# Start step of the attention items in the interleaved attention and gated-linear-attention block

A Trainium2 kernel in raw Bass, reviewed for correctness before it was run.

## The reference

~~~python
import jax, jax.numpy as jnp
from jax import lax
import numpy as np
D_MODEL = 1024
BATCH = 1
SEQ = 512
DEPTH = 2
ALPHA = (2 * DEPTH) ** 0.25
BETA = (8 * DEPTH) ** -0.25
LN_EPS = 1e-5
A_HEADS = 8
A_HEAD_DIM = 64
IDX_HEADS = 8
IDX_DIM = 64
TOPK_MAX = 256
Q_BLOCK = 128
G_HEADS = 4
G_DK = 128
G_DV = 128
G_RANK = 16
G_TAU = 16.0
G_CHUNK = 64
M_INNER = 2 * D_MODEL
M_HEADS = 4
M_DH = M_INNER // M_HEADS
M_CONV = 4
M_QKV_BLOCK = 4
M_CHUNK = 64
D_FF = 4 * D_MODEL
A_WIDTH = A_HEADS * A_HEAD_DIM
G_WIDTH = G_HEADS * G_DV
EVEN_SPLITS = (A_HEADS * A_HEAD_DIM, A_HEAD_DIM, A_HEAD_DIM,
               IDX_HEADS * IDX_DIM, IDX_DIM, IDX_HEADS,
               G_HEADS * G_DK, G_HEADS * G_DK, G_HEADS * G_DV, G_HEADS * G_DV, G_RANK)
EVEN_COLS = sum(EVEN_SPLITS)
kernel_name = "hybrid_dsa_gla_mlstm_deepnorm"
def layer_norm(x, g, b):
    xf = x.astype(jnp.float32)
    mu = jnp.mean(xf, axis=-1, keepdims=True)
    var = jnp.mean(jnp.square(xf - mu), axis=-1, keepdims=True)
    return ((xf - mu) * lax.rsqrt(var + LN_EPS) * g + b).astype(x.dtype)
def head_norm(x, g):
    xf = x.astype(jnp.float32)
    mu = jnp.mean(xf, axis=-1, keepdims=True)
    var = jnp.mean(jnp.square(xf - mu), axis=-1, keepdims=True)
    return (xf - mu) * lax.rsqrt(var + LN_EPS) * g
def to_chunks(t, L):
    B, H, S = t.shape[:3]
    return jnp.moveaxis(t.reshape(B, H, S // L, L, *t.shape[3:]), 2, 0)
def from_chunks(t):
    t = jnp.moveaxis(t, 0, 2)
    B, H, NC, L = t.shape[:4]
    return t.reshape(B, H, NC * L, *t.shape[4:])
def dsa_attention(q, k, v, qi, ki, wi):
    B, S = q.shape[:2]
    topk = min(TOPK_MAX, S // 4)
    nb = S // Q_BLOCK
    key_pos = jnp.arange(S)
    def block(args):
        qb, qib, wib, start = args
        qpos = start + jnp.arange(Q_BLOCK)
        causal = key_pos[None, :] <= qpos[:, None]
        logits = jnp.einsum('bqhd,bsd->bqhs', qib, ki) * IDX_DIM ** -0.5
        score = jnp.einsum('bqh,bqhs->bqs', wib * IDX_HEADS ** -0.5, jax.nn.relu(logits))
        score = jnp.where(causal[None], score.astype(jnp.float32), -jnp.inf)
        _, idx = lax.top_k(score, topk)
        valid = idx <= qpos[None, :, None]
        kg = jax.vmap(lambda kk, ii: kk[ii])(k, idx)
        vg = jax.vmap(lambda vv, ii: vv[ii])(v, idx)
        s = jnp.einsum('bqhd,bqkd->bqhk', qb, kg).astype(jnp.float32) * A_HEAD_DIM ** -0.5
        s = jnp.where(valid[:, :, None, :], s, -jnp.inf)
        p = jax.nn.softmax(s, axis=-1).astype(vg.dtype)
        return jnp.einsum('bqhk,bqkd->bqhd', p, vg)
    def blocks(t):
        return jnp.moveaxis(t.reshape(B, nb, Q_BLOCK, *t.shape[2:]), 1, 0)
    starts = jnp.arange(nb) * Q_BLOCK
    out = lax.map(block, (blocks(q), blocks(qi), blocks(wi), starts))
    return jnp.moveaxis(out, 0, 1).reshape(B, S, A_HEADS * A_HEAD_DIM)
def gla_chunked(q, k, v, log_a):
    B, H = q.shape[:2]
    tri = jnp.tril(jnp.ones((G_CHUNK, G_CHUNK), bool))
    def step(state, inp):
        qc, kc, vc, ac = inp
        bcum = jnp.cumsum(ac, axis=2)
        o_inter = jnp.einsum('bhld,bhde->bhle', qc * jnp.exp(bcum), state)
        diff = bcum[:, :, :, None, :] - bcum[:, :, None, :, :]
        diff = jnp.where(tri[None, None, :, :, None], diff, -jnp.inf)
        att = jnp.einsum('bhtd,bhsd,bhtsd->bhts', qc, kc, jnp.exp(diff))
        o_intra = jnp.einsum('bhts,bhse->bhte', att, vc)
        g = bcum[:, :, -1]
        kd = kc * jnp.exp(g[:, :, None, :] - bcum)
        state = jnp.exp(g)[..., None] * state + jnp.einsum('bhsd,bhse->bhde', kd, vc)
        return state, o_inter + o_intra
    s0 = jnp.zeros((B, H, G_DK, G_DV), jnp.float32)
    _, o = lax.scan(step, s0, (to_chunks(q, G_CHUNK), to_chunks(k, G_CHUNK),
                               to_chunks(v, G_CHUNK), to_chunks(log_a, G_CHUNK)))
    return from_chunks(o)
def mlstm_chunked(q, k, v, li, lf):
    B, H = q.shape[:2]
    tri = jnp.tril(jnp.ones((M_CHUNK, M_CHUNK), bool))
    def step(carry, inp):
        C, n, m = carry
        qc, kc, vc, lic, lfc = inp
        b = jnp.cumsum(lfc, axis=-1)
        D = b[..., :, None] - b[..., None, :] + lic[..., None, :]
        D = jnp.where(tri, D, -jnp.inf)
        inter = b + m[..., None]
        m_t = jnp.maximum(inter, jnp.max(D, axis=-1))
        w_inter = jnp.exp(inter - m_t)
        P = jnp.exp(D - m_t[..., None]) * jnp.einsum('bhtd,bhsd->bhts', qc, kc)
        num = w_inter[..., None] * jnp.einsum('bhtd,bhde->bhte', qc, C) + jnp.einsum('bhts,bhse->bhte', P, vc)
        den = w_inter * jnp.einsum('bhtd,bhd->bht', qc, n) + jnp.sum(P, axis=-1)
        h = num / jnp.maximum(jnp.abs(den), jnp.exp(-m_t))[..., None]
        g = b[..., -1]
        d_end = g[..., None] - b + lic
        m_new = jnp.maximum(g + m, jnp.max(d_end, axis=-1))
        wk = jnp.exp(d_end - m_new[..., None])
        decay = jnp.exp(g + m - m_new)
        C = decay[..., None, None] * C + jnp.einsum('bhs,bhsd,bhse->bhde', wk, kc, vc)
        n = decay[..., None] * n + jnp.einsum('bhs,bhsd->bhd', wk, kc)
        return (C, n, m_new), h
    init = (jnp.zeros((B, H, M_DH, M_DH), jnp.float32), jnp.zeros((B, H, M_DH), jnp.float32),
            jnp.zeros((B, H), jnp.float32))
    _, h = lax.scan(step, init, (to_chunks(q, M_CHUNK), to_chunks(k, M_CHUNK), to_chunks(v, M_CHUNK),
                                 to_chunks(li, M_CHUNK), to_chunks(lf, M_CHUNK)))
    return from_chunks(h)
def causal_conv(x, w):
    return lax.conv_general_dilated(x, w[:, None, :].astype(x.dtype), window_strides=(1,),
                                    padding=[(w.shape[0] - 1, 0)],
                                    dimension_numbers=('NWC', 'WIO', 'NWC'),
                                    feature_group_count=x.shape[-1])
def even_mixer(x, w_in, g_w2, g_b2, g_norm, w_out):
    B, S, _ = x.shape
    split_idx = np.cumsum(EVEN_SPLITS)[:-1].tolist()
    (a_q, a_k, a_v, i_q, i_k, i_w,
     g_q, g_k, g_v, g_r, g_lr) = jnp.split(x @ w_in, split_idx, axis=-1)
    a_out = dsa_attention(a_q.reshape(B, S, A_HEADS, A_HEAD_DIM), a_k, a_v,
                          i_q.reshape(B, S, IDX_HEADS, IDX_DIM), i_k, i_w)
    log_a = jax.nn.log_sigmoid((g_lr @ g_w2 + g_b2).astype(jnp.float32)) / G_TAU
    def heads(t, d):
        return t.reshape(B, S, G_HEADS, d).transpose(0, 2, 1, 3).astype(jnp.float32)
    o = gla_chunked(heads(g_q, G_DK) * G_DK ** -0.5, heads(g_k, G_DK), heads(g_v, G_DV), heads(log_a, G_DK))
    o = head_norm(o.transpose(0, 2, 1, 3), g_norm).reshape(B, S, G_WIDTH).astype(x.dtype)
    o = o * jax.nn.silu(g_r)
    return jnp.concatenate([a_out, o], axis=-1) @ w_out
def odd_mixer(x, w_in, conv_w, conv_b, w_q, w_k, w_v, w_gate, b_gate, skip, norm_g, w_out):
    B, S, _ = x.shape
    x_m, o_pre = jnp.split(x @ w_in, 2, axis=-1)
    x_c = jax.nn.silu(causal_conv(x_m, conv_w) + conv_b)
    def blockdiag(t, w):
        t = t.reshape(B, S, M_INNER // M_QKV_BLOCK, M_QKV_BLOCK)
        return jnp.einsum('bsnd,nde->bsne', t, w).reshape(B, S, M_INNER)
    q = blockdiag(x_c, w_q)
    k = blockdiag(x_c, w_k)
    v = blockdiag(x_m, w_v)
    gates = (jnp.concatenate([q, k, v], axis=-1) @ w_gate + b_gate).astype(jnp.float32)
    i_pre, f_pre = jnp.split(gates.transpose(0, 2, 1), 2, axis=1)
    def heads(t):
        return t.reshape(B, S, M_HEADS, M_DH).transpose(0, 2, 1, 3).astype(jnp.float32)
    h = mlstm_chunked(heads(q), heads(k) * M_DH ** -0.5, heads(v), i_pre, jax.nn.log_sigmoid(f_pre))
    h = h.transpose(0, 2, 1, 3) * jax.nn.sigmoid(o_pre.astype(jnp.float32)).reshape(B, S, M_HEADS, M_DH)
    y = head_norm(h, norm_g).reshape(B, S, M_INNER) + skip * x_c.astype(jnp.float32)
    return y.astype(x.dtype) @ w_out
def sqrelu_mlp(x, w1, w2):
    h = jax.nn.relu(x @ w1)
    return (h * h) @ w2
def setup_inputs(seed: int = 0) -> dict:
    key = jax.random.key(seed)
    ks = iter(jax.random.split(key, 32))
    def nrm(shape, scale):
        return jax.random.normal(next(ks), shape, jnp.float32) * scale
    NE = (DEPTH + 1) // 2
    NO = DEPTH // 2
    nblk = M_INNER // M_QKV_BLOCK
    f_bias = jnp.linspace(3.0, 6.0, M_HEADS, dtype=jnp.float32)[None, :] + nrm((NO, M_HEADS), 0.01)
    i_bias = nrm((NO, M_HEADS), 0.1)
    return {
        "x": nrm((BATCH, SEQ, D_MODEL), 1.0),
        "ev_w_in": nrm((NE, D_MODEL, EVEN_COLS), D_MODEL ** -0.5),
        "ev_g_w2": nrm((NE, G_RANK, G_HEADS * G_DK), G_RANK ** -0.5),
        "ev_g_b2": nrm((NE, G_HEADS * G_DK), 0.1),
        "ev_g_norm": 1.0 + nrm((NE, G_HEADS, G_DV), 0.02),
        "ev_w_out": nrm((NE, A_WIDTH + G_WIDTH, D_MODEL), (A_WIDTH + G_WIDTH) ** -0.5 * BETA),
        "od_w_in": nrm((NO, D_MODEL, 2 * M_INNER), D_MODEL ** -0.5),
        "od_conv_w": nrm((NO, M_CONV, M_INNER), M_CONV ** -0.5),
        "od_conv_b": nrm((NO, M_INNER), 0.02),
        "od_w_q": nrm((NO, nblk, M_QKV_BLOCK, M_QKV_BLOCK), M_QKV_BLOCK ** -0.5),
        "od_w_k": nrm((NO, nblk, M_QKV_BLOCK, M_QKV_BLOCK), M_QKV_BLOCK ** -0.5),
        "od_w_v": nrm((NO, nblk, M_QKV_BLOCK, M_QKV_BLOCK), M_QKV_BLOCK ** -0.5),
        "od_w_gate": nrm((NO, 3 * M_INNER, 2 * M_HEADS), (3 * M_INNER) ** -0.5),
        "od_b_gate": jnp.concatenate([i_bias, f_bias], axis=-1),
        "od_skip": 1.0 + nrm((NO, M_INNER), 0.02),
        "od_norm": 1.0 + nrm((NO, M_HEADS, M_DH), 0.02),
        "od_w_out": nrm((NO, M_INNER, D_MODEL), M_INNER ** -0.5 * BETA),
        "ln1_g": 1.0 + nrm((DEPTH, D_MODEL), 0.02),
        "ln1_b": nrm((DEPTH, D_MODEL), 0.02),
        "ln2_g": 1.0 + nrm((DEPTH, D_MODEL), 0.02),
        "ln2_b": nrm((DEPTH, D_MODEL), 0.02),
        "mlp_w1": nrm((DEPTH, D_MODEL, D_FF), D_MODEL ** -0.5),
        "mlp_w2": nrm((DEPTH, D_FF, D_MODEL), D_FF ** -0.5 * BETA),
    }
def reference(x, ev_w_in, ev_g_w2, ev_g_b2, ev_g_norm, ev_w_out,
              od_w_in, od_conv_w, od_conv_b, od_w_q, od_w_k, od_w_v, od_w_gate, od_b_gate,
              od_skip, od_norm, od_w_out,
              ln1_g, ln1_b, ln2_g, ln2_b, mlp_w1, mlp_w2):
    for l in range(DEPTH):
        j = l // 2
        if l % 2 == 0:
            h = even_mixer(x, ev_w_in[j], ev_g_w2[j], ev_g_b2[j], ev_g_norm[j], ev_w_out[j])
        else:
            h = odd_mixer(x, od_w_in[j], od_conv_w[j], od_conv_b[j], od_w_q[j], od_w_k[j], od_w_v[j],
                          od_w_gate[j], od_b_gate[j], od_skip[j], od_norm[j], od_w_out[j])
        x = layer_norm(ALPHA * x + h, ln1_g[l], ln1_b[l])
        x = layer_norm(ALPHA * x + sqrelu_mlp(x, mlp_w1[l], mlp_w2[l]), ln2_g[l], ln2_b[l])
    return x
_drawn_inputs = setup_inputs
def setup_inputs(seed=0):
    import zlib
    import numpy as np
    out = dict(_drawn_inputs(seed))
    spreads = {}
    factors = {'ev_g_w2': 3.042,
     'ev_g_b2': 7.019,
     'ev_g_norm': 8.0,
     'od_conv_b': 4.598,
     'od_skip': 8.0,
     'od_norm': 8.0}
    for name, (base, spread) in spreads.items():
        noise = np.random.default_rng([zlib.crc32(name.encode()), seed]).standard_normal(out[name].shape)
        drawn = base * np.exp(spread * noise) if base else spread * noise
        out[name] = __import__('jax').numpy.asarray(drawn.astype(out[name].dtype))
    for name, factor in factors.items():
        out[name] = (out[name] * factor).astype(out[name].dtype)
    return out
~~~

## The kernel before

This version passed the check below.

Parts that the change does not touch are left out, as marked.

~~~python
from contextlib import ExitStack
import concourse.bass as bass
from concourse import mybir
F32 = mybir.dt.float32
F32R = mybir.dt.float32r
U32 = mybir.dt.uint32
ALU = mybir.AluOpType
ACT = mybir.ActivationFunctionType
AX = mybir.AxisListType
P = 128
SLOTS = 8
WIDE = 512
NEG = -3.0e38
MASKED = -1.0e30
LN_EPS = 1e-5
A_HEADS, A_DIM, TOPK = 8, 64, 128
G_HEADS, G_DIM, G_RANK, G_TAU = 4, 128, 16, 16.0
M_HEADS, M_CONV, M_BLK = 4, 4, 4
def hybrid_trunk(nc, x, ev_w_in, ev_g_w2, ev_g_b2, ev_g_norm, ev_w_out, od_w_in, od_conv_w, od_conv_b,
                 od_w_q, od_w_k, od_w_v, od_w_gate, od_b_gate, od_skip, od_norm, od_w_out,
                 ln1_g, ln1_b, ln2_g, ln2_b, mlp_w1, mlp_w2, out):
    _, S, D = x.shape
    T = S // P
    KD = D // P
    DEPTH = ln1_g.shape[0]
    ALPHA = (2 * DEPTH) ** 0.25
    FF = mlp_w1.shape[2]
    CH = FF // WIDE
    INNER = od_w_out.shape[1]
    DH = INNER // M_HEADS
    CT = DH // P
    assert (S, D, KD, T, DH) == (512, 1024, SLOTS, 4, WIDE)
    AQ, AK, AV = 0, 512, 576
    IQ, IK, IW = 640, 1152, 1216
    GQ, GK, GV, GR, GLR = 1224, 1736, 2248, 2760, 3272
# ... lines 36 to 45 left out
    LAPS = [column_lap(w_in, IQ, 512), small_lap, column_lap(w_in, AQ, 512), column_lap(w_in, GQ, 512),
            column_lap(w_in, GK, 512), column_lap(w_in, GR, 512), column_lap(w_in, GV, 512),
            column_lap(ev_w_out[0], 0, WIDE), column_lap(ev_w_out[0], WIDE, WIDE)]
    L_IQ, L_SMALL, L_AQ, L_GQ, L_GK, L_GR, L_GV, L_WO = range(8)
    WIDTHS = {L_SMALL: P + 96 + G_RANK}
# ... lines 51 to 59 left out
    L_XM = len(LAPS)
    for h in range(M_HEADS):
        LAPS.append(column_lap(od_w_in[0], h * WIDE, WIDE))
    L_GATE, L_PROJ = {}, {}
# ... lines 64 to 71 left out
    N_LAPS = len(LAPS)
    top = ExitStack()
    def sem(name):
        return top.enter_context(nc.semaphore(name))
    def sbuf(scope, name, shape, dt=F32):
        return scope.enter_context(nc.sbuf_tensor(name, shape, dt))
    with top:
# ... lines 79 to 89 left out
        ps = top.enter_context(nc.psum_tensor("ps", [P, 8, WIDE], F32))
# ... lines 91 to 228 left out
        HEAD_KS, TAIL_KS = range(0, 1), range(1, SLOTS)
# ... lines 230 to 406 left out
        ITEMS = [(b, h) for b in range(1, T) for h in range(A_HEADS)]
        ROUNDS = TOPK // 8
        EARLY_ROUNDS = ROUNDS // 2
        def topk_round(dve, step, b, r):
            n = (b + 1) * P
            src = score[:, b - 1, 0:n] if r == 0 else left[:, 0:n]
            step(dve.max(best8[:], src))
            step(dve.match_replace(out=left[:, 0:n], in_to_replace=best8[:], in_values=src, imm_value=NEG))
        def topk_mask(dve, b):
            n = (b + 1) * P
            dve.tensor_scalar(key_mask[:, b, 0:n], left[:, 0:n], NEG / 3, MASKED, ALU.is_gt,
                              ALU.mult).then_inc(chosen, 1)
        def causal_select(pool, ap, fill):
            return pool.affine_select(out=ap, in_=ap, compare_op=ALU.is_ge, fill=fill, base=0,
                                      pattern=[[-1, P]], channel_multiplier=1)
        O_IQ, O_SMALL, O_TURNED, O_AQ, O_GQ, O_GK, O_GR, O_GV = 4, 8, 10, 14, 18, 22, 26, 30
        loga = relu_buf[:]
        with nc.Block() as block:
            @block.sync
            def _(sp):
                for lap in range(L_IQ + 1, L_WO + 2):
                    load_lap(sp, lap)
            @block.tensor
            def _(pe):
                pe.wait_ge(xp_lo, n_xp[0])
                lap_T(pe, L_IQ, full_banks(0))
                lap_T(pe, L_SMALL, [(ps[:, 4, :], 0, P), (ps[0:96 + G_RANK, 5, :], P, 96 + G_RANK)])
                pe.wait_ge(proj_out, O_IQ)
                lap_T(pe, L_AQ, full_banks(0))
                pe.wait_ge(proj_out, O_SMALL)
                for t in range(T):
                    pe.transpose(ps[:, 6, 8 * t:8 * t + 8], iwT[:, t * P:(t + 1) * P], ident[64:72, 64:72])
                for t in range(T):
                    mm = pe.transpose(ps[:, 6, 64 + 64 * t:128 + 64 * t], avT[:, t * P:(t + 1) * P],
                                      ident[64:P, 64:P])
                mm.then_inc(small_turned, 1)
                pe.wait_ge(keys_doubled, 32)
                pe.wait_ge(proj_out, O_TURNED)
                for u, (b, h) in enumerate(ITEMS):
                    if u >= 4:
                        pe.wait_ge(relu_done, u - 3)
                    r = slice(64 * (h % 2), 64 * (h % 2) + 64)
                    pe.matmul(ps[:, 4 + u % 4, 0:(b + 1) * P], iqT[r, h // 2, b * P:(b + 1) * P],
                              ikT[r, 0:(b + 1) * P], start=True, stop=True).then_inc(logits_done, 1)
                pe.wait_ge(params, 32)
                pe.wait_ge(relu_done, len(ITEMS))
                for c in range(T):
                    pe.matmul(ps[:, 4 + c, :], lrT[:, c * P:(c + 1) * P], g_w2, start=True, stop=True).then_inc(gate_mm, 1)
                pe.wait_ge(proj_out, O_AQ)
                lap_T(pe, L_GQ, full_banks(0))
                pe.wait_ge(loga_done, T)
                for h in range(G_HEADS):
                    for c in range(T):
                        mm = pe.matmul(ps[:, 4 + h, c * P:(c + 1) * P], loga[:, c, h * P:(h + 1) * P],
                                       tri_tau[:], start=True, stop=True)
                    mm.then_inc(cum_done, 1)
                pe.wait_ge(b_ready, G_HEADS)
                lap_T(pe, L_GK, full_banks(4))
                pe.wait_ge(proj_out, O_GQ)
                lap_N(pe, L_GR, 0)
                pe.wait_ge(proj_out, O_GK)
                lap_N(pe, L_GV, 4)
            @block.scalar
            def _(act):
                def copy_out(dst, src, scale=1.0):
                    act.activation(dst, src, ACT.Copy, scale=scale).then_inc(proj_out, 1)
                def copy_banks(dst, bank0, scale=1.0):
                    for j in range(4):
                        copy_out(dst[:, j, :], ps[:, bank0 + j, :], scale)
                round_lap(act, L_IQ, TAIL_KS)
                for t in range(T):
                    act.mul(resid[:, t, :], resid[:, t, :], ALPHA)
                round_lap(act, L_SMALL)
                act.wait_ge(w_used, lap_done(L_IQ))
                copy_banks(iqT, 0)
                round_lap(act, L_AQ)
                act.wait_ge(w_used, lap_done(L_SMALL))
                copy_out(akT[0:64, :], ps[0:64, 4, :])
                copy_out(avT, ps[64:P, 4, :])
                copy_out(ikT[0:64, :], ps[0:64, 5, :])
                act.wait_ge(lr_ones, 1)
                copy_out(misc[64:96 + G_RANK, :], ps[64:96 + G_RANK, 5, :])
                act.wait_ge(proj_out, O_SMALL)
                act.dma_start(ikT[64:128, :], ikT[0:64, :]).then_inc(keys_doubled, 16)
                act.dma_start(akT[64:128, :], akT[0:64, :]).then_inc(keys_doubled, 16)
                round_lap(act, L_GQ)
                act.wait_ge(small_turned, 1)
                copy_out(iw[:].rearrange("p t h -> p (t h)"), ps[:, 6, 0:8 * T], A_HEADS ** -0.5)
                copy_out(av[:].rearrange("p t d -> p (t d)"), ps[:, 6, 64:64 + 64 * T])
                act.wait_ge(w_used, lap_done(L_AQ))
                copy_banks(aqT, 0)
                for u, (b, h) in enumerate(ITEMS):
                    act.wait_ge(logits_done, u + 1)
                    if u >= 4:
                        act.wait_ge(score_added, u - 3)
                    act.activation(relu_buf[:, u % 4, 0:(b + 1) * P], ps[:, 4 + u % 4, 0:(b + 1) * P], ACT.Relu,
                                   scale=A_DIM ** -0.5).then_inc(relu_done, 1)
                step = stepper(act, "act", act_step)
                act.wait_ge(score_added, len(ITEMS))
                for c in range(T):
                    act.wait_ge(gate_mm, c + 1)
                    ins = act.activation(loga[:, c, :], ps[:, 4 + c, :], ACT.Abs)
                step(ins)
                step(act.activation(loga, loga, ACT.Exp, scale=-1.0))
                act.activation(loga, loga, ACT.Ln, bias=1.0).then_inc(ln_done, 1)
                round_lap(act, L_GK)
                for h in range(G_HEADS):
                    act.wait_ge(cum_done, h + 1)
                    act.activation(bcum[:, h, :], ps[:, 4 + h, :], ACT.Copy).then_inc(b_ready, 1)
                act.wait_ge(w_used, lap_done(L_GQ))
                copy_banks(gqT, 0, G_DIM ** -0.5)
                round_lap(act, L_GR)
                act.wait_ge(w_used, lap_done(L_GK))
                copy_banks(gkT, 4)
                round_lap(act, L_GV)
                act.wait_ge(w_used, lap_done(L_GR))
                for t in range(T):
                    act.activation(gr[:, t, :], ps[:, t, :], ACT.Silu).then_inc(proj_out, 1)
                round_lap(act, L_WO)
            @block.vector
            def _(dve):
                step = stepper(dve, "dve", dve_step)
                dve.memset(lrT, 1.0).then_inc(lr_ones, 1)
                split_lap(dve, L_IQ, TAIL_KS)
                split_lap(dve, L_SMALL)
                split_lap(dve, L_AQ)
                split_lap(dve, L_GQ)
                dve.wait_ge(proj_out, O_TURNED)
                for u, (b, h) in enumerate(ITEMS):
                    n = (b + 1) * P
                    dve.wait_ge(relu_done, u + 1)
                    if h == 0:
                        ins = dve.tensor_scalar(score[:, b - 1, 0:n], relu_buf[:, u % 4, 0:n], iw[:, b, 0:1], None,
                                                ALU.mult)
                    else:
                        dve.wait_ge(score_added, u)
                        ins = dve.scalar_tensor_tensor(out=score[:, b - 1, 0:n], in0=relu_buf[:, u % 4, 0:n],
                                                       scalar=iw[:, b, h:h + 1], in1=score[:, b - 1, 0:n],
                                                       op0=ALU.mult, op1=ALU.add)
                    ins.then_inc(score_added, 1)
                dve.wait_ge(ln_done, 1)
                for c in range(T):
                    dve.scalar_tensor_tensor(out=loga[:, c, :], in0=ps[:, 4 + c, :], scalar=0.0, in1=loga[:, c, :],
                                             op0=ALU.min, op1=ALU.subtract).then_inc(loga_done, 1)
                tiles = [(lap, k) for lap in range(L_GK, L_WO + 1) for k in range(SLOTS)]
                for b in range(1, T):
                    dve.wait_ge(causal_done, b)
                    for r in range(ROUNDS if b < T - 1 else EARLY_ROUNDS):
                        topk_round(dve, step, b, r)
                        if tiles and r % 5 != 0:
                            split_tile(dve, *tiles.pop(0))
                    if b < T - 1:
                        topk_mask(dve, b)
                for lap, k in tiles:
                    split_tile(dve, lap, k)
            @block.gpsimd
            def _(pool):
                step = stepper(pool, "pool", pool_step)
                def causal(ap, fill):
                    return causal_select(pool, ap, fill)
                step(pool.memset(key_mask[:, 0, 0:P], 0.0))
                causal(key_mask[:, 0, 0:P], MASKED).then_inc(mask_ready, 1)
                for b in range(1, T):
                    pool.wait_ge(score_added, b * A_HEADS)
                    causal(score[:, b - 1, b * P:(b + 1) * P], NEG).then_inc(causal_done, 1)
                for b in range(1, T - 1):
                    pool.wait_ge(chosen, b)
                    causal(key_mask[:, b, b * P:(b + 1) * P], MASKED).then_inc(mask_ready, 1)
        idx.close()
        mix = ExitStack()
        s_neg = sbuf(mix, "s_neg", [P, 2, S])
        prob = sbuf(mix, "prob", [P, 2, S])
        probT = sbuf(mix, "probT", [P, 2, S])
        min_neg = sbuf(mix, "min_neg", [P, T * A_HEADS])
        row_sum = sbuf(mix, "row_sum", [P, T * A_HEADS])
        row_inv = sbuf(mix, "row_inv", [P, T * A_HEADS])
        q_exp = x_space[:, 0:4, :]
        ebcum = x_space[:, 4:8, :]
        diff = x_space[:, 8:12, :]
        expd = diff
        k_lev = x_space[:, 12:14, :]
        q_lev = x_space[:, 14:15, :].rearrange("p o (n q) -> p (o n) q", n=2)
        k_end = k_lev[:, (8 - 1) % 2, :]
        k_endT = sbuf(mix, "k_endT", [P, 3 * P])
        attT = sbuf(mix, "attT", [P, 2, S])
        state = sbuf(mix, "state", [P, 2, 3, G_DIM])
        g_norm = sbuf(mix, "g_norm", [P, WIDE])
        g_stat = sbuf(mix, "g_stat", [P, T, 6])
        g_mv = sbuf(mix, "g_mv", [P, T, G_HEADS, 2])
        s_done, s_masked, exp_done = sem("s_done"), sem("s_masked"), sem("exp_done")
        pt_done, pt_out, pv_done, o_out = sem("pt_done"), sem("pt_out"), sem("pv_done"), sem("o_out")
        eb_ready, qe_ready = sem("eb_ready"), sem("qe_ready")
        diff_ready, expd_ready, lev_ready = sem("diff_ready"), sem("expd_ready"), sem("lev_ready")
        lev_mm, lev_kept = sem("lev_mm"), sem("lev_kept")
        kend_turned, kend_out = sem("kend_turned"), sem("kend_out")
        su_mm, s_ready, o_mm = sem("su_mm"), sem("s_ready"), sem("o_mm")
        sg_ready, o_gated, var_ready, std_ready = sem("sg_ready"), sem("o_gated"), sem("var_ready"), sem("std_ready")
        g_norm_landed, attT_zero = sem("g_norm_landed"), sem("attT_zero")
        QH = [(b, h) for b in range(T) for h in range(A_HEADS)]
        LEV = 8
        N_LEV = G_HEADS * LEV
        EXP_B, Q_EXP = 4, 6
        FIRST = 3
        FIRST_ITEM = 6
        AHEAD = 3
        STEPS = range(max(FIRST + N_LEV + 6, FIRST_ITEM + len(QH) + 2))
        ROUND_STEPS = (0, 1, 2, 3, 4, 6, 8, 10)
        MASK_LEVEL = 12
        assert len(ROUND_STEPS) == ROUNDS - EARLY_ROUNDS
        def item_at(step, ahead=0):
            i = step - FIRST_ITEM + ahead
            return i if 0 <= i < len(QH) else None
        def level_at(step, ahead=0):
            n = step - FIRST + ahead
            return n if 0 <= n < N_LEV else None
        def head_after(step, steps):
            h, lev = divmod(step - FIRST - steps, LEV)
            return h if lev == LEV - 1 and 0 <= h < G_HEADS else None
        def blocks_of(ap, half):
            return ap.rearrange("p (b j) -> p b j", j=2 * half)
        with nc.Block() as block:
            @block.sync
            def _(sp):
                sp.dma_start(g_norm[:], ev_g_norm[0:1].rearrange("o h d -> o (h d)").broadcast_to([P, WIDE])
                             ).then_inc(g_norm_landed, 16)
            @block.tensor
            def _(pe):
                def scores(i):
                    b, h = QH[i]
                    r = slice(64 * (h % 2), 64 * (h % 2) + 64)
                    if i == 0:
                        pe.wait_ge(proj_out, O_GV)
                    if i >= 2:
                        pe.wait_ge(s_masked, i - 1)
                    pe.matmul(ps[:, 4 + i % 2, 0:(b + 1) * P], aqT[r, h // 2, b * P:(b + 1) * P], akT[r, 0:(b + 1) * P],
                              start=True, stop=True).then_inc(s_done, 1)
                def turn(i):
                    b, h = QH[i]
                    pe.wait_ge(exp_done, i + 1)
                    if i >= 1:
                        pe.wait_ge(pt_out, i)
                    for kt in range(b + 1):
                        mm = pe.transpose(ps[:, 6, kt * P:(kt + 1) * P], prob[:, i % 2, kt * P:(kt + 1) * P], ident[:])
                    mm.then_inc(pt_done, 1)
                def values(i):
                    b, h = QH[i]
                    pe.wait_ge(pt_out, i + 1)
                    if b >= 1 and h == 0:
                        pe.wait_ge(o_out, b)
                    for kt in range(b + 1):
                        mm = pe.matmul(ps[:, 7, h * A_DIM:(h + 1) * A_DIM], probT[:, i % 2, kt * P:(kt + 1) * P],
                                       av[:, kt, :], start=(kt == 0), stop=(kt == b))
                    mm.then_inc(pv_done, 1)
                def level(n):
                    h, lev = divmod(n, LEV)
                    pe.wait_ge(lev_ready, n + 1)
                    if n >= 2:
                        pe.wait_ge(lev_kept, n - 1)
                    for c in range(T):
                        cs, us = slice(c * P, (c + 1) * P), slice(c * P // 2, (c + 1) * P // 2)
                        if lev < 7:
                            mm = pe.matmul(ps[:, n % 2, us], k_lev[:, n % 2, cs], q_lev[:, n % 2, us],
                                           start=True, stop=True)
                        else:
                            mm = pe.matmul(ps[:, n % 2, cs], gkT[:, h, cs], gqT[:, h, cs], start=True, stop=True)
                    mm.then_inc(lev_mm, 1)
                def turn_keys(h):
                    if h >= 1:
                        pe.wait_ge(s_ready, 3 * h)
                    for c in range(T - 1):
                        mm = pe.transpose(ps[:, 2, c * P:(c + 1) * P], k_end[:, c * P:(c + 1) * P], ident[:])
                    mm.then_inc(kend_turned, 1)
                def contributions(h):
                    pe.wait_ge(kend_out, h + 1)
                    if h == 0:
                        pe.wait_ge(proj_out, O_GV)
                    for c in range(T - 1):
                        cs, hs = slice(c * P, (c + 1) * P), slice(h * P, (h + 1) * P)
                        mm = pe.matmul(ps[:, 2, cs], k_endT[:, cs], gv[:, c, hs], start=True, stop=True)
                    mm.then_inc(su_mm, 1)
                def outputs(h):
                    pe.wait_ge(lev_kept, (h + 1) * LEV)
                    pe.wait_ge(s_ready, 3 * (h + 1))
                    pe.wait_ge(qe_ready, 1)
                    if h >= 1:
                        pe.wait_ge(o_gated, T * h)
                    for c in range(T):
                        cs, hs = slice(c * P, (c + 1) * P), slice(h * P, (h + 1) * P)
                        mm = pe.matmul(ps[:, 3, cs], attT[:, h % 2, cs], gv[:, c, hs], start=True, stop=(c == 0))
                        if c >= 1:
                            mm = pe.matmul(ps[:, 3, cs], q_exp[:, h, cs], state[:, h % 2, c - 1, :], start=False,
                                           stop=True)
                    mm.then_inc(o_mm, 1)
                for i in STEPS:
                    if item_at(i) is not None:
                        scores(item_at(i))
                    if item_at(i, -1) is not None:
                        turn(item_at(i, -1))
                    if item_at(i, -2) is not None:
                        values(item_at(i, -2))
                    if head_after(i, 1) is not None:
                        turn_keys(head_after(i, 1))
                    if head_after(i, 2) is not None:
                        contributions(head_after(i, 2))
                    if head_after(i, 3) is not None:
                        outputs(head_after(i, 3))
                    if level_at(i) is not None:
                        level(level_at(i))
            @block.scalar
            def _(act):
                step = stepper(act, "act", act_step)
                def exponential(i):
                    b, h = QH[i]
                    n = (b + 1) * P
                    act.wait_ge(s_masked, i + 1)
                    if i >= 2:
                        act.wait_ge(pt_done, i - 1)
                    act.activation(prob[:, i % 2, 0:n], s_neg[:, i % 2, 0:n], ACT.Exp, scale=-1.0,
                                   bias=min_neg[:, i:i + 1], accum_out=row_sum[:, i:i + 1]).then_inc(exp_done, 1)
                def copy_pt(i):
                    n = (QH[i][0] + 1) * P
                    act.wait_ge(pt_done, i + 1)
                    if i >= 2:
                        act.wait_ge(pv_done, i - 1)
                    act.activation(probT[:, i % 2, 0:n], ps[:, 6, 0:n], ACT.Copy).then_inc(pt_out, 1)
                def exp_level(n):
                    lev = n % LEV
                    act.wait_ge(diff_ready, n + 1)
                    if lev < 7:
                        half = 64 >> lev
                        d, e = blocks_of(diff[:, n % 4, :], half), blocks_of(expd[:, n % 4, :], half)
                        act.activation(e[:, :, half:], d[:, :, half:], ACT.Exp)
                        act.activation(e[:, :, :half], d[:, :, :half], ACT.Exp, scale=-1.0).then_inc(expd_ready, 1)
                    else:
                        act.activation(expd[:, n % 4, :], diff[:, n % 4, :], ACT.Exp, scale=-1.0).then_inc(expd_ready, 1)
                def copy_keys(h):
                    act.wait_ge(kend_turned, h + 1)
                    if h >= 1:
                        act.wait_ge(su_mm, h)
                    act.activation(k_endT[:], ps[:, 2, 0:3 * P], ACT.Copy).then_inc(kend_out, 1)
                for i in STEPS:
                    if item_at(i, -1) is not None:
                        copy_pt(item_at(i, -1))
                    if item_at(i) is not None:
                        exponential(item_at(i))
                    if i == EXP_B:
                        act.activation(ebcum, bcum[:], ACT.Exp).then_inc(eb_ready, 1)
                    if level_at(i, AHEAD - 1) is not None:
                        exp_level(level_at(i, AHEAD - 1))
                    if 1 <= i <= T:
                        act.activation(gv[:, i - 1, :], ps[:, 3 + i, :], ACT.Copy).then_inc(proj_out, 1)
                    if head_after(i, 1) is not None:
                        copy_keys(head_after(i, 1))
                act.wait_ge(var_ready, G_HEADS)
                act.activation(g_std[:], g_mv[:, :, :, 1], ACT.Sqrt, bias=eps[:, 0:1]).then_inc(std_ready, 1)
            @block.gpsimd
            def _(pool):
                step = stepper(pool, "pool", pool_step)
                step(pool.memset(k_lev, 0.0))
                for n in range(N_LEV):
                    h, lev = divmod(n, LEV)
                    pool.wait_ge(expd_ready, n + 1)
                    if n >= 2:
                        pool.wait_ge(lev_mm, n - 1)
                    if lev == 1 and h >= 1:
                        pool.wait_ge(kend_turned, h)
                    if lev < 7:
                        half = 64 >> lev
                        e = blocks_of(expd[:, n % 4, :], half)
                        pool.tensor_tensor(q_lev[:, n % 2, :].rearrange("p (b j) -> p b j", j=half),
                                           blocks_of(gqT[:, h, :], half)[:, :, half:], e[:, :, half:], ALU.mult)
                        pool.tensor_tensor(blocks_of(k_lev[:, n % 2, :], half)[:, :, :half],
                                           blocks_of(gkT[:, h, :], half)[:, :, :half], e[:, :, :half],
                                           ALU.mult).then_inc(lev_ready, 1)
                    else:
                        pool.tensor_tensor(k_end, gkT[:, h, :], expd[:, n % 4, :], ALU.mult).then_inc(lev_ready, 1)
                    if n == MASK_LEVEL:
                        pool.wait_ge(chosen, T - 1)
                        causal_select(pool, key_mask[:, T - 1, (T - 1) * P:], MASKED).then_inc(mask_ready, 1)
                    if 2 <= n < 2 + T:
                        c = n - 2
                        pool.wait_ge(g_norm_landed, 16)
                        pool.tensor_tensor(gr[:, c, :], gr[:, c, :], g_norm[:], ALU.mult).then_inc(sg_ready, 1)
            @block.vector
            def _(dve):
                step = stepper(dve, "dve", dve_step)
                def mask(i):
                    b, h = QH[i]
                    n = (b + 1) * P
                    if h == 0:
                        dve.wait_ge(mask_ready, b + 1)
                    dve.wait_ge(s_done, i + 1)
                    if i >= 2:
                        dve.wait_ge(exp_done, i - 1)
                    dve.tensor_tensor_reduce(out=s_neg[:, i % 2, 0:n], in0=ps[:, 4 + i % 2, 0:n], in1=key_mask[:, b, 0:n],
                                             scale=-A_DIM ** -0.5, scalar=3.0e38, op0=ALU.add, op1=ALU.min,
                                             accum_out=min_neg[:, i:i + 1]).then_inc(s_masked, 1)
                def normalise(b):
                    dve.wait_ge(pv_done, (b + 1) * A_HEADS)
                    hs = slice(b * A_HEADS, (b + 1) * A_HEADS)
                    step(dve.reciprocal(row_inv[:, hs], row_sum[:, hs]))
                    dve.tensor_tensor(cat[:, b, 0:A_HEADS * A_DIM].rearrange("p (h d) -> p h d", h=A_HEADS),
                                      ps[:, 7, :].rearrange("p (h d) -> p h d", h=A_HEADS),
                                      row_inv[:, hs].unsqueeze(2).broadcast_to([P, A_HEADS, A_DIM]),
# ... lines 811 to 951 left out
        def mlp_stage(layer, L0, final=False, with_pool=None):
# ... lines 953 to 958 left out
            HB = m * CH * 4
            AB = n_added[0]
# ... lines 961 to 963 left out
            DOWN_LAST = L0 + 2 * CH - 1
# ... lines 965 to 1072 left out
        NC = INNER // P
        OFF = [sum((T - j) * P for j in range(i)) for i in range(T)]
# ... lines 1075 to 1081 left out
        N_BLK = NC * M_BLK
# ... lines 1083 to 1088 left out
        N_PARAMS = 28
# ... lines 1090 to 1127 left out
        PAD = M_CONV - 1
# ... lines 1129 to 1331 left out
        AB = n_added[0]
        near = lambda h: 4 if h % 2 == 0 else 0
        far = lambda h: 4 - near(h)
        LAST = M_HEADS - 1
        SOONER, LATER = range(SLOTS - 2), range(SLOTS - 2, SLOTS)
# ... lines 1337 to 1557 left out
_INS = ["x", "ev_w_in", "ev_g_w2", "ev_g_b2", "ev_g_norm", "ev_w_out", "od_w_in", "od_conv_w", "od_conv_b",
        "od_w_q", "od_w_k", "od_w_v", "od_w_gate", "od_b_gate", "od_skip", "od_norm", "od_w_out",
        "ln1_g", "ln1_b", "ln2_g", "ln2_b", "mlp_w1", "mlp_w2"]
def kernel(**inputs):
# ... lines 1562 to 1567 left out
    for name in _INS:
        a = _np.ascontiguousarray(inputs[name])
        arrays[f"in_{name}"] = a
        args.append(nc.dram_tensor(f"in_{name}", a.shape, _mybir.dt.from_np(a.dtype), kind="ExternalInput").ap())
    shape = tuple(inputs["x"].shape)
    args.append(nc.dram_tensor("out_0", shape, _mybir.dt.float32, kind="ExternalOutput").ap())
# ... lines 1574 to 1577 left out
~~~

## The change

One block interleaves two streams over a shared step counter: 32 sparse-attention items (scores, mask, exponential, transpose, values) and 32 levels of the gated linear attention. The change starts the attention stream two steps earlier, with `FIRST_ITEM` going from 6 to 4. Attention work then fills engine time near the front of the loop, and the last item finishes sooner relative to the levels. Every helper derives its item from `item_at`, so all engines shift together.

~~~diff
--- before.py
+++ after.py
@@ -606,9 +606,9 @@
         LEV = 8
         N_LEV = G_HEADS * LEV
         EXP_B, Q_EXP = 4, 6
         FIRST = 3
-        FIRST_ITEM = 6
+        FIRST_ITEM = 4
         AHEAD = 3
         STEPS = range(max(FIRST + N_LEV + 6, FIRST_ITEM + len(QH) + 2))
         ROUND_STEPS = (0, 1, 2, 3, 4, 6, 8, 10)
         MASK_LEVEL = 12
~~~

## The check

The check is the build for the chip, then a run in the instruction-level simulator with its race detector on. The run must end, and the outputs must be finite and agree with the reference within bounds. The ways it can end:

A. it passes
B. a data race: two accesses to the same memory (SBUF, PSUM or DRAM) that nothing orders, a PSUM bank conflict among them
C. a semaphore race: a wait that different increments can meet, or an increment or clear that is not ordered with a wait and can change what the wait sees
D. deadlock or hang: instructions wait on each other for ever, whether the build finds the cycle, the simulator stops, or the run times out
E. NaN or inf turns up in an output or on the way
F. wrong values: finite, but they differ from the reference by more than the check allows
G. a read of memory that was never written or still holds another tile's data, or an access out of bounds
H. the build refuses the kernel: no space, an operand or instruction that the hardware rules do not allow, or a check of the builder such as low-precision accumulation
I. the chip stops the program with an error

## The review, before the run

**What moves.** `item_at(step)` is now `step - 4`. `scores(0)` and `exponential(0)` fall in step 4, `turn(0)` and `copy_pt(0)` in step 5, and `values(0)` in step 6. The levels, the `gv` copies (`1 <= i <= T`, steps 1 to 4) and `EXP_B = 4` stay where they were. Attention item 0 therefore now shares step 4 with the last `gv` copy.

**`proj_out` count.** The earlier block raises it 4 (iq), 4 (small), 2 (turned), 4 (aq), 4 (gq), 4 (gk) and 4 (gr), which makes 26 = `O_GR`. That block projects `L_GV` into banks 4 to 7 but does not copy it out. The remaining four increments come only from this block's ACT loop: `act.activation(gv[:, i - 1, :], ps[:, 3 + i, :], ACT.Copy).then_inc(proj_out, 1)` at i = 1, 2, 3, 4. `O_GV = 30` therefore needs all four copies.

**PE at step 4.** `scores(0)` executes `pe.wait_ge(proj_out, O_GV)`, because it overwrites bank 4, which held a `gv` projection. The guard is right and needs the copy from ACT's step 4.

**ACT at step 4, in program order.**
1. `copy_pt(item_at(4, -1))` is skipped, since the item would be -1.
2. `exponential(item_at(4))` is `exponential(0)`, which begins with `act.wait_ge(s_masked, 1)`.
3. `ebcum` exponential.
4. `exp_level(3)`.
5. The `gv[:, 3, :]` copy, which brings `proj_out` to 30.

**The cycle.**
- ACT sits at `s_masked >= 1`, with `proj_out` at 26 + 3 = 29.
- `s_masked` is raised only by DVE's `mask(0)`, which first does `dve.wait_ge(s_done, i + 1)`, that is 1.
- `s_done` is raised by the matmul of `scores(0)`, which PE holds behind `proj_out >= 30`.
- The thirtieth increment is behind ACT's wait in the same in-order stream.

None of the three engines can advance. This holds wherever DVE's omitted loop places `mask(0)`, since the function waits on `s_done` itself.

**Why the old value worked.** With 6, `exponential(0)` was in ACT's step 6, after all four copies. A value of 5 would also be safe, because step 4 would finish before it. At 4 the order inside the step decides, and the exponential comes before the copy.

**Could anything break the cycle?** `s_masked` is created for this block, so it carries no earlier counts. These are raw engine streams with explicit semaphores, so no scheduler moves the copy ahead of the wait. The second `O_GV` wait, in `contributions(0)`, comes later on PE and adds nothing.

**Checked and found safe.**
- Steps 1 to 3: ACT issues `exp_level` 0, 1, 2 and three copies; PE reaches `level(0)` at step 3. None of this involves items.
- `STEPS`: max(3 + 32 + 6, 4 + 32 + 2) = 41, and the old value was max(41, 40) = 41. All items and levels still fit.
- Score banks 4 and 5, transpose bank 6 and value bank 7 are guarded by the `O_GV` wait, so the earlier start does not race with the `gv` copies.
- The two-deep `s_neg`, `prob` and `probT` rings use item-indexed waits (`exp_done, i - 1`, `pt_done, i - 1`, `pv_done, i - 1`), which do not depend on the start step.
- `key_mask` for block 3 is guarded by `mask_ready`. Its first item is 24, now at step 28, well after `MASK_LEVEL = 12`.
- Shapes, dtypes, allocations and arithmetic are unchanged.

**Least trusted place.** The order of `exponential(item_at(i))` before the `gv` copy in ACT's step 4, against the `O_GV` wait in `scores(0)`.

Chances: A 3%, B 1%, C 1%, D 93%, E 0.5%, F 0.5%, G 0.5%, H 0.3%, I 0.2%.

Forecast: D

## The result

The version deadlocked.

~~~text
DeadlockException: Deadlock detected!
simulate(): machine quiescent with 46 timeline(s) still parked — deadlock:
  core 0 I-11779: parked on DeviceAcquire { device: Engine { engine: DVE, component: WAIT_STAGE }, role: OTHER, parts: DeviceParts { mask: 65535, mode: 0 } }
  core 0 I-1875: parked on DeviceAcquire { device: Engine { engine: PE, component: WAIT_STAGE }, role: OTHER, parts: DeviceParts { mask: 65535, mode: 0 } }
  core 0 I-1875: parked on SemWait { wait: SyncWait { sync_type: semaphore, id: 133, ant_name: Some("proj_out"), wait_mode: sem_ge_imm, wait_value: Some(30), wait_reg: None }, receive_overhead_ns: 29 }
  core 0 I-1877: parked on DeviceAcquire { device: Engine { engine: PE, component: WAIT_STAGE }, role: OTHER, parts: DeviceParts { mask: 65535, mode: 0 } }
  core 0 I-1878: parked on DeviceAcquire { device: Engine { engine: PE, component: WAIT_STAGE }, role: OTHER, parts: DeviceParts { mask: 65535, mode: 0 } }
  core 0 I-1879: parked on DeviceAcquire { device: Engine { engine: PE, component: WAIT_STAGE }, role: OTHER, parts: DeviceParts { mask: 65535, mode: 0 } }
  core 0 I-1880: parked on DeviceAcquire { device: Engine { engine: PE, component: WAIT_STAGE }, role: OTHER, parts: DeviceParts { mask: 65535, mode: 0 } }
  core 0 I-1881: parked on DeviceAcquire { device: Engine { engine: PE, component: WAIT_STAGE }, role: OTHER, parts: DeviceParts { mask: 65535, mode: 0 } }
  core 0 I-1883: parked on DeviceAcquire { device: Engine { engine: PE, component: WAIT_STAGE }, role: OTHER, parts: DeviceParts { mask: 65535, mode: 0 } }
  core 0 I-1885: parked on DeviceAcquire { device: Engine { engine: PE, component: WAIT_STAGE }, role: OTHER, parts: DeviceParts { mask: 65535, mode: 0 } }
  core 0 I-2470: parked on DeviceAcquire { device: Engine { engine: Activation, component: WAIT_STAGE }, role: OTHER, parts: DeviceParts { mask: 65535, mode: 0 } }
  core 0 I-2470: parked on SemWait { wait: SyncWait { sync_type: semaphore, id: 149, ant_name: Some("s_masked"), wait_mode: sem_ge_imm, wait_value: Some(1), wait_reg: None }, receive_overhead_ns: 8 }
  core 0 I-2471: parked on DeviceAcquire { device: Engine { engine: Activation, component: WAIT_STAGE }, role: OTHER, parts: DeviceParts { mask: 65535, mode: 0 } }
  core 0 I-2473: parked on DeviceAcquire { device: Engine { engine: Activation, component: WAIT_STAGE }, role: OTHER, parts: DeviceParts { mask: 65535, mode: 0 } }
  core 0 I-2474: parked on DeviceAcquire { device: Engine { engine: Activation, component: WAIT_STAGE }, role: OTHER, parts: DeviceParts { mask: 65535, mode: 0 } }
[cut]
~~~

## The repair

A later version passed the same check. Against the failing version:

~~~diff
--- before.py
+++ after.py
@@ -601,22 +601,22 @@
         kend_turned, kend_out = sem("kend_turned"), sem("kend_out")
         su_mm, s_ready, o_mm = sem("su_mm"), sem("s_ready"), sem("o_mm")
         sg_ready, o_gated, var_ready, std_ready = sem("sg_ready"), sem("o_gated"), sem("var_ready"), sem("std_ready")
         g_norm_landed, attT_zero = sem("g_norm_landed"), sem("attT_zero")
         QH = [(b, h) for b in range(T) for h in range(A_HEADS)]
         LEV = 8
         N_LEV = G_HEADS * LEV
         EXP_B, Q_EXP = 4, 6
         FIRST = 3
-        FIRST_ITEM = 4
+        FIRST_ITEM = 5
         AHEAD = 3
         STEPS = range(max(FIRST + N_LEV + 6, FIRST_ITEM + len(QH) + 2))
-        ROUND_STEPS = (0, 1, 2, 3, 4, 6, 8, 10)
+        ROUND_STEPS = (0, 1, 2, 4, 6, 8, 10, 11)
         MASK_LEVEL = 12
         assert len(ROUND_STEPS) == ROUNDS - EARLY_ROUNDS
         def item_at(step, ahead=0):
             i = step - FIRST_ITEM + ahead
             return i if 0 <= i < len(QH) else None
         def level_at(step, ahead=0):
             n = step - FIRST + ahead
             return n if 0 <= n < N_LEV else None
         def head_after(step, steps):
~~~

## Why

**The lines.** The change moves item 0 to step 4: `item_at` subtracts `FIRST_ITEM`, so `item_at(4)` is now 0. Three pieces of code then meet at item 0.

- PE, in `scores`: `if i == 0: pe.wait_ge(proj_out, O_GV)`, with `O_GV` equal to 30. The wait protects banks 4 to 7, where the earlier block left the `L_GV` projection.
- ACT, in its step loop: `exponential(item_at(i))` comes first. `act.activation(gv[:, i - 1, :], ps[:, 3 + i, :], ACT.Copy).then_inc(proj_out, 1)` comes later in the same loop body and runs for steps 1 to 4.
- DVE, in `mask`: `dve.wait_ge(s_done, i + 1)` precedes the instruction that raises `s_masked`.

**The count.** The earlier block raises `proj_out` by 4 for iq, 4 for the small lap, 2 for the turned pieces, and 4 each for aq, gq, gk and gr, which gives 26. ACT's steps 1 to 3 in this block add three, which gives 29. The thirtieth increment is the copy at the end of ACT's step 4.

**Order in each stream, then the waits.** In ACT's stream at step 4, `copy_pt` is skipped because its item would be -1. Next comes `exponential(0)` with `act.wait_ge(s_masked, i + 1)`, that is 1. After it come the `ebcum` exponential, `exp_level(3)`, and last the fourth `gv` copy. In PE's stream the `O_GV` wait stands before the matmul that raises `s_done`.

So PE waits for an increment that stands behind ACT's wait. ACT waits for `s_masked`, which DVE raises only after `s_done`, and `s_done` stands behind PE's wait. No engine in the ring can move.

The tool message shows two sides of the ring: PE parked on `proj_out` at `wait_value: Some(30)` and Activation parked on `s_masked` at `wait_value: Some(1)`. Among ACT's waits on `s_masked`, only `exponential(0)` asks for 1.

**The repair.** `FIRST_ITEM = 5` removes the ring. `item_at(4)` is None again, so ACT reaches the fourth `gv` copy in step 4 without waiting for any attention item. `exponential(0)` moves to step 5, after the thirtieth increment in ACT's order, so PE's `O_GV` wait can be met. This cures the fault: both waits are unchanged and the copy now precedes the wait that depends on it. The bound is that `FIRST_ITEM` must be greater than `T`, which is 4, as long as the loop body keeps its order.

The edit to `ROUND_STEPS` keeps eight entries and names none of the semaphores in the ring. It cannot break the cycle, because PE, ACT and `mask` would still wait as described. The lines that use it are left out. The two edits were tested together, so 5 with the old `ROUND_STEPS` is not run.

Keeping 4 and placing the `gv` copy before `exponential` in ACT's loop body should also remove this ring; that is not run.

**What is not settled.** The message is cut, and its one printed DVE line shows only a `DeviceAcquire`. DVE's wait on `s_done` therefore rests on `mask`, and the value 29 rests on the count above, since the message prints the threshold and not the current value.

## On a chip

It would hang on a chip too, since the code puts the three waits in a ring that no instruction can break; no run on hardware is shown. The Trainium skill, "Trainium Architecture — The Big Picture", says engines run separate instruction streams and synchronise only through semaphores, and "Debugging Trainium Hangs" lists unsatisfiable semaphore waits as a cause of hangs.

## The review in hindsight

The review was right in letter and cause. The step that decided it was listing ACT's step 4 in program order and counting `proj_out` to 29. That put the thirtieth increment behind `s_masked >= 1` while PE needed 30, and the tool message shows exactly these two waits.

It also said that "A value of 5 would also be safe, because step 4 would finish before it." The repair uses 5 and passed, though together with a new `ROUND_STEPS`, so the run does not test 5 alone.

One small flaw lies in the safe list: "now at step 28, well after `MASK_LEVEL = 12`" compares a step with a level. `MASK_LEVEL` is tested against `n` in the Pool loop, and PE issues level 12 in step 15. The conclusion stands, because `mask` waits on `mask_ready`.

## What to carry to other kernels

When a change shifts one of two interleaved streams to an earlier step, list each in-order engine's instructions in the first step where the streams now share work. For each wait there, find the increment that completes its count and check that no wait ahead of it in that increment's own stream depends on the waiter. A guard that correctly prevents an overwrite can still deadlock when its last increment comes later in the same loop body than a wait on the guarded work.
